# A change to a kernel

A Trainium2 kernel in Tile. Each change is traced through the code before it is run; then its result is given, and at the end why.

## The inputs

From the reference program:

~~~python
D_MODEL = 1024
BATCH = 1
SEQ = 1024
DEPTH = 2
N_MIXERS = 2
N_A = (DEPTH + N_MIXERS - 1) // N_MIXERS
N_B = DEPTH // N_MIXERS
RWKV_HEAD = 64
RWKV_HEADS = D_MODEL // RWKV_HEAD
D_DECAY_LORA = max(32, int(round(1.8 * D_MODEL ** 0.5 / 32)) * 32)
D_AAA_LORA = max(32, int(round(1.8 * D_MODEL ** 0.5 / 32)) * 32)
D_MV_LORA = max(32, int(round(1.3 * D_MODEL ** 0.5 / 32)) * 32)
D_GATE_LORA = max(32, int(round(0.6 * D_MODEL ** 0.8 / 32)) * 32)
GN_EPS = RWKV_HEAD * 1e-5
ATT_HEADS = 16
ATT_HEAD_DIM = D_MODEL // ATT_HEADS
KV_LATENT = 128
IDX_HEADS = 8
IDX_DIM = 64
TOPK_MAX = 256
TOPK_DIV = 4
Q_BLOCK = 128
DSA_PROJ = ATT_HEADS * ATT_HEAD_DIM + KV_LATENT + IDX_HEADS * IDX_DIM + IDX_DIM + IDX_HEADS
REL_BUCKETS = 32
REL_MAX_DIST = 128
FFN_HIDDEN = -(-8 * D_MODEL // (3 * 256)) * 256
DEEPNORM_ALPHA = (2 * DEPTH) ** 0.25
DEEPNORM_BETA = (8 * DEPTH) ** -0.25
LN_EPS = 1e-5
kernel_name = 'hybrid_rwkv7_dsa_deepnorm_adaln'
~~~

The reference program's inputs, by name, type and shape:

~~~text
x: float32 [1, 1024, 1024]
c: float32 [1, 1024]
ada_w: float32 [2, 1024, 6144]
ada_b: float32 [2, 6144]
ln_g: float32 [2, 2, 1024]
ln_b: float32 [2, 2, 1024]
ffn_w_in: float32 [2, 1024, 5632]
ffn_w_out: float32 [2, 2816, 1024]
rwkv_mu: float32 [1, 6, 1024]
rwkv_w_rkv: float32 [1, 3, 1024, 1024]
rwkv_w0: float32 [1, 1024]
rwkv_w1: float32 [1, 1024, 64]
rwkv_w2: float32 [1, 64, 1024]
rwkv_a0: float32 [1, 1024]
rwkv_a1: float32 [1, 1024, 64]
rwkv_a2: float32 [1, 64, 1024]
rwkv_v0: float32 [0, 1024]
rwkv_v1: float32 [0, 1024, 32]
rwkv_v2: float32 [0, 32, 1024]
rwkv_g1: float32 [1, 1024, 160]
rwkv_g2: float32 [1, 160, 1024]
rwkv_k_k: float32 [1, 1024]
rwkv_k_a: float32 [1, 1024]
rwkv_r_k: float32 [1, 16, 64]
rwkv_lnx_g: float32 [1, 1024]
rwkv_lnx_b: float32 [1, 1024]
rwkv_w_out: float32 [1, 1024, 1024]
dsa_w_in: float32 [1, 1024, 1736]
dsa_kv_norm: float32 [1, 128]
dsa_w_uk: float32 [1, 16, 64, 128]
dsa_w_uv: float32 [1, 16, 128, 64]
dsa_w_out: float32 [1, 1024, 1024]
rel_bias: float32 [32, 16]
~~~

## The kernel

This version passes the check below. Parts that the changes do not touch are left out, as marked.

~~~python
import math
from contextlib import ExitStack
import numpy as np
import concourse.bass as bass
import concourse.tile as tile
from concourse import mybir
from concourse._compat import with_exitstack
F32 = mybir.dt.float32
F32R = mybir.dt.float32r
BF16 = mybir.dt.bfloat16
I32 = mybir.dt.int32
I16 = mybir.dt.int16
AF = mybir.ActivationFunctionType
OP = mybir.AluOpType
AX = mybir.AxisListType
PSUM = bass.MemoryType.PSUM
P = 128
T = 1024
D = 1024
KT = D // P
HN = 512
NTT = HN // P
FH = 2816
FT = FH // P
KAPPA = math.exp(-0.5)
ALPHA = 4.0 ** 0.25
LN_EPS = 1e-5
GN_EPS = 64e-5
RMS_EPS = 1e-6
# ... lines 30 to 42 stand in the diff
            a[64 * e:64 * e + 64, C_SEL + ft * 32 + (ft // 4) * 2 + e] = 1.0
    s, t = p % 64, np.arange(64)
    for e in range(2):
        krow = (p // 64) != e
        a[:, C_M + e * 128:C_M + e * 128 + 64] = (s[:, None] < t[None, :]) & krow[:, None]
        a[:, C_M + e * 128 + 64:C_M + e * 128 + 128] = s[:, None] <= t[None, :]
    a[:, C_M64:C_M64 + 64] = s[:, None] > t[None, :]
    a[:, C_RST:C_RST + 64] = (t != 0)[None, :]
    a[:, C_CS:C_CS + P] = np.where(p[None, :] <= p[:, None], 0.0, LOWEST)
    a[:, C_CN:C_CN + P] = np.where(p[None, :] <= p[:, None], 0.0, NEG)
    a[0:P:32, C_E4] = 1.0
    oh = np.zeros((32, 384), np.float32)
    for i in range(384):
        n = 255 - i
        if 0 <= n <= 127:
# ... lines 58 to 62 left out
            oh[31, i] -= 1.0
    return a, oh
def dap(ap, off, dims):
    return bass.AP(tensor=ap.tensor, offset=ap.offset + off, ap=[list(d) for d in dims])
@with_exitstack
def trunk(ctx, tc, a, out):
    nc = tc.nc
    S = ctx.enter_context
    def pool(st, name, bufs=1, space=None):
        kw = {} if space is None else {"space": space}
        return st.enter_context(tc.tile_pool(name=name, bufs=bufs, reuse_waits="tile", **kw))
    cp = pool(ctx, "const")
    wp = pool(ctx, "w")
    cur = []
    def banks(st, name, **bufs):
        cur.append((pool(st, name, space=PSUM), bufs))
        st.callback(cur.pop)
    def psx(tag):
# ... lines 81 to 87 stand in the diff
    G = nc.gpsimd
    dma = nc.sync.dma_start
    def act(o, i, f=AF.Identity, **kw):
        return A.activation(o, i, f, **kw)
    def sub(eng, lo, x, hi):
        eng.tensor_tensor(lo, x, hi.bitcast(F32), op=OP.subtract)
    def hilo(hi, lo, x, eng=G):
        V.tensor_scalar(hi, x, 1.0, None, op0=OP.mult)
        sub(eng, lo, x, hi)
    def gmul(o, x, y):
        G.tensor_tensor(o, x, y, op=OP.mult)
# ... lines 99 to 105 stand in the diff
    modf = cp.tile([P, 2, 48], F32, name="modf")
    sa = ExitStack()
    banks(sa, "psA", t=2, u=1, g=2, l=3)
    with ExitStack() as st:
        p0 = pool(st, "p0")
        r1 = p0.tile([P, P], F32, name="r1")
        r2 = p0.tile([P, P], F32, name="r2")
        r3 = p0.tile([P, P], F32, name="r3")
        n = 0
        for nm in ("rwkv_mu", "rwkv_w0", "rwkv_a0", "rwkv_k_k", "rwkv_k_a", "rwkv_r_k", "rwkv_lnx_g", "rwkv_lnx_b"):
            k = 48 if nm == "rwkv_mu" else 8
            dma(r1[n:n + k, :], dap(a[nm], 0, [[P, k], [1, P]]))
            n += k
        dma(r2[0:32, :], dap(a["ln_g"], 0, [[P, 32], [1, P]]))
        dma(r2[32:64, :], dap(a["ln_b"], 0, [[P, 32], [1, P]]))
        dma(r2[64:112, :], dap(a["ada_b"], 0, [[P, 48], [1, P]]))
        dma(r3[0:48, :], dap(a["ada_b"], 6 * D, [[P, 48], [1, P]]))
# ... lines 123 to 126 left out
        pt = pst()
# ... lines 128 to 147 left out
    low = [V, V, G]
    def wst():
        return wp.tile([P, 1024], F32, tag="wst", bufs=3, name="wst")
    def split(st, n=1024, step=512):
        hi, lo = [], []
        for c in range(0, n, step):
            m = min(step, n - c)
            h_ = wp.tile([P, 512], F32R, tag="whi", bufs=6, name="whi")
            l_ = wp.tile([P, 512], F32R, tag="wlo", bufs=6, name="wlo")
# ... lines 157 to 159 left out
            hi.append(h_)
            lo.append(l_)
        return hi, lo
    def wcols(w, off, ld, ncol=P):
        st = wst()
        dma(st[:, :KT * ncol].rearrange("p (k n) -> p k n", n=ncol), dap(w, off, [[ld, P], [P * ld, KT], [1, ncol]]))
        kp = 512 // ncol
        hi, lo = split(st, KT * ncol, kp * ncol)
        v = lambda t: [t[k // kp][:, k % kp * ncol:k % kp * ncol + ncol] for k in range(KT)]
        return v(hi), v(lo)
    def wrows(w, k0, nk, col, ld):
        st = wst()
        dma(st[:, :nk * 512].rearrange("p (k n) -> p k n", n=512),
            dap(w, k0 * P * ld + col, [[ld, P], [P * ld, nk], [1, 512]]))
        hi, lo = split(st, nk * 512)
        return hi, lo
    def mm3(o, lh, ll, rh, rl, first, last):
# ... lines 177 to 187 stand in the diff
        for j in range(j0, j1):
            o = psx("l")
            for k2 in range(4):
                st = stage()
                dma(st.rearrange("p (k n) -> p k n", n=512),
                    dap(a["ada_w"], l * D * 6 * D + 2 * k2 * P * 6 * D + j * 512, [[6 * D, P], [P * 6 * D, 2], [1, 512]]))
                for i in range(2):
                    k = 2 * k2 + i
                    q = 32 * (k % 4)
                    mm(o[q:q + 32, :], csr[:, k, :], st[:, i * 512:i * 512 + 512], start=k < 4, stop=k >= 4,
                       skip_group_check=True)
                if k2 < 3:
                    yield
            pm = tmp()
            A.copy(pm, o)
            mp = pst()
            for i in range(4):
                mm(mp[:, i:i + 1], pm[:, i * P:(i + 1) * P], e4, start=i == 0, stop=True, skip_group_check=True)
            V.tensor_tensor(modf[:, l, j * 4:j * 4 + 4], mp[:, 0:4], adb[l][:, j * 4:j * 4 + 4], op=OP.add)
            yield
    def take(gen, n=1000):
# ... lines 209 to 214 stand in the diff
            st = stage()
            dma(st.rearrange("p (k n) -> p k n", n=512),
                dap(a["ada_w"], l * D * 6 * D + 2 * k2 * P * 6 * D + j * 512, [[6 * D, P], [P * 6 * D, 2], [1, 512]]))
            for i in range(2):
                k = 2 * k2 + i
                if k == 0:
                    V.tensor_scalar(acc, st[:, 0:512], csr[:, 0, 0:1], None, op0=OP.mult)
                else:
                    V.scalar_tensor_tensor(acc, st[:, i * 512:i * 512 + 512], csr[:, k, 0:1], acc, op0=OP.mult, op1=OP.add)
        mp = pst()
        for i in range(4):
            mm(mp[:, i:i + 1], acc[:, i * P:(i + 1) * P], ones, start=i == 0, stop=True, skip_group_check=True)
        V.tensor_tensor(modf[:, l, j * 4:j * 4 + 4], mp[:, 0:4], adb[l][:, j * 4:j * 4 + 4], op=OP.add)
    def ada_done(l, tmp):
        pt = pst()
        nc.tensor.transpose(pt[:48, :P], modf[:, l, :], ident)
# ... lines 231 to 233 left out
    hsc = cp.tile([P, 4, 8], F32, name="hsc")
    hbi = cp.tile([P, 4, 8], F32, name="hbi")
    def hin_vec(l, s):
# ... lines 237 to 242 left out
        else:
            pl, p_s = (i - 1) // 2, (i - 1) % 2
# ... lines 245 to 247 left out
    BW = 384
    bsd = tc.dram_tile([16, P * (BW + 1)], F32, name="bsd")
    def bias_table():
        st = wst()
# ... lines 252 to 258 left out
    with ExitStack() as st:
        ta = pool(st, "ada0")
        take(ada(0, 0, 4, lambda: ta.tile([P, D], F32, tag="ast", bufs=12, name="ast"),
# ... lines 262 to 294 left out
    def rwkv_head(hf, p1, res):
        h = [p1.tile([P, 513], F32, tag="h", bufs=8, name="h") for _ in range(KT)]
        for ft in range(KT):
# ... lines 298 to 301 left out
        for tt in range(NTT):
            xt = wst()
            dma(xt, a["x"][0, hf * HN + tt * P:hf * HN + tt * P + P, :])
            for q in range(2):
                pt = pst()
# ... lines 307 to 325 left out
        ga = lr().rearrange("p (k n) -> p k n", n=128)
# ... lines 327 to 330 left out
        for ft in range(KT):
# ... lines 332 to 342 left out
        for src, r0, n in ((pg, 0, 128), (pg2, 128, 32)):
# ... lines 344 to 351 left out
    def rwkv_proj(hf, p1, head, between):
# ... lines 353 to 355 left out
        def mix2(m):
            hi, lo = [], []
            for ft in range(KT):
                t = mix(m, ft)
                hi.append(p1.tile([P, HN], F32R, tag="xs", bufs=20, name="xs"))
# ... lines 361 to 391 left out
        xh, xl = mix2(1)
# ... lines 393 to 395 left out
        for ft in range(KT):
# ... lines 397 to 405 left out
        xh, xl = mix2(2)
# ... lines 407 to 416 left out
        for ft in range(KT):
# ... lines 418 to 430 left out
            at = tmp("sp", 4)
# ... lines 432 to 439 left out
            k2 = tmp("sp", 4)
# ... lines 441 to 443 left out
            for e in range(2):
                r0 = 64 * e
# ... lines 446 to 452 left out
        xh, xl = mix2(0)
        ss = psu()
        for ft in range(KT):
# ... lines 456 to 463 left out
            mm(ss[q:q + 32, :], cst[:, C_SEL + ft * 32:C_SEL + ft * 32 + 32], rk, start=ft < 4, stop=ft >= 4,
               skip_group_check=True)
# ... lines 466 to 480 left out
                t_ = tp.tile([P, 256], F32, tag="tt", bufs=1, name="tt")
# ... lines 482 to 500 left out
        for lh in (n1, t1):
# ... lines 502 to 514 left out
        for hf in range(2):
            dma(dap(tsd[hf], 32 * 64, [[4096, P], [64, 32], [1, 32]]), zz.rearrange("p (a b) -> p a b", b=32))
    with ExitStack() as st:
        tpA = pool(st, "tinvA")
        p1 = pool(st, "proj")
        heads = [[], []]
# ... lines 521 to 531 left out
        def between1(i):
            if i < 8:
                take(ti[0], 9)
                take(ad, 2)
            elif i == 8:
                take(ad)
                ada_done(0, tmp_)
                hin_vec(0, 1)
            elif i < 16:
                take(ti[1], 9)
                if i % 2 == 0:
                    tinv_merge(0, (i - 10) // 2, tpA)
            else:
                take(ti[1])
                tinv_merge(0, 3, tpA)
        take(hg[0])
        rwkv_proj(0, p1, heads[0], between0)
        take(hg[1])
# ... lines 550 to 556 stand in the diff
    def hint():
        return hp.tile([P, HN], F32R, tag="hin", bufs=16, name="hin")
    def ln_tiles(l, s, big):
        g = gbp.tile([P, D], F32, tag="G", name="G")
        dma(g, dap(modd[l], (24 * s + 16) * P, [[0, P], [1, D]]))
        if 2 * l + s == 0:
            return g, None, None
        i = 2 * l + s - 1
        lg, lb = big(), big()
        dma(lg, dap(a["ln_g"], i * D, [[0, P], [1, D]]))
        dma(lb, dap(a["ln_b"], i * D, [[0, P], [1, D]]))
        V.tensor_scalar(lg, lg, ALPHA, None, op0=OP.mult)
        V.tensor_scalar(lb, lb, ALPHA, None, op0=OP.mult)
        return g, lg, lb
    def resid(l, s, hf, tt, lnt, r=None):
        held = r is not None
        if not held:
            r = rz.tile([P, D], F32, tag="R", bufs=4, name="R")
        i = 2 * l + s
        if i == 0:
            dma(r, a["x"][0, hf * HN + tt * P:hf * HN + tt * P + P, :])
            V.tensor_scalar(r, r, ALPHA, None, op0=OP.mult)
        else:
            if not held:
                dma(r, zd[i - 1][hf][tt * P:tt * P + P, :])
            G.tensor_tensor(r, r, lnt[1], op=OP.mult)
            G.tensor_tensor(r, r, lnt[2], op=OP.add)
        return r
    def evac_y(r, o, n, lnt, tp):
        t = tp()
        V.scalar_tensor_tensor(t, lnt[0][:, n * 512:n * 512 + 512], 1.0, o, op0=OP.add, op1=OP.mult)
        V.tensor_tensor(r[:, n * 512:n * 512 + 512], r[:, n * 512:n * 512 + 512], t, op=OP.add)
    def layernorm(l, s, hf, tt, r, tp):
        st6 = tp.tile([P, 2, 6], F32, tag="st6", bufs=2, name="st6")
        for n in range(2):
            V.bn_stats(st6[:, n, :], r[:, n * 512:n * 512 + 512])
        mv = tp.tile([P, 4], F32, tag="mv", bufs=2, name="mv")
        V.bn_aggr(mv[:, 0:2], st6)
        V.tensor_scalar(mv[:, 1:2], mv[:, 1:2], LN_EPS, None, op0=OP.add)
        G.tensor_tensor(mv[:, 2:3], mv[:, 1:2], mhalf[:, 0:1], op=OP.pow)
        V.scalar_tensor_tensor(mv[:, 3:4], mv[:, 0:1], -1.0, mv[:, 2:3], op0=OP.mult, op1=OP.mult)
        act(r, r, scale=mv[:, 2:3], bias=mv[:, 3:4])
        i = 2 * l + s
        if i == 2:
            pass
        elif i < 3:
            dma(zd[i][hf][tt * P:tt * P + P, :], r)
        else:
            V.tensor_tensor(r, r, fin[0], op=OP.mult)
            V.tensor_tensor(r, r, fin[1], op=OP.add)
            dma(out[0, hf * HN + tt * P:hf * HN + tt * P + P, :], r)
    fin = []
    def out_proj(w, l, s, hf, xh, xl, tp, big, yt):
        lnt = ln_tiles(l, s, big)
        rr = [resid(l, s, hf, tt, lnt) for tt in range(NTT)]
        for n in range(2):
            o = quad()
            for k2 in range(KT // 2):
                wh, wl = wrows(w, 2 * k2, 2, n * 512, D)
                for tt in range(NTT):
                    for i in range(2):
                        k = 2 * k2 + i
                        mm3(o[tt], xh[k][:, tt * P:tt * P + P], xl[k][:, tt * P:tt * P + P], wh[i], wl[i],
                            k == 0, k == KT - 1)
            for tt in range(NTT):
                evac_y(rr[tt], o[tt], n, lnt, yt)
        for tt in range(NTT):
            layernorm(l, s, hf, tt, rr[tt], tp)
        return rr
    with ExitStack() as st:
# ... lines 627 to 636 left out
        s_cur = p2.tile([P, KT, 64], F32, tag="S", bufs=2, name="S")
# ... lines 638 to 649 left out
        def pre_chunk(hf, c):
# ... lines 651 to 672 left out
            for p in range(KT):
                for e in range(2):
                    r0 = 64 * (1 - e)
                    mm(o[r0:r0 + 64, p * 64:p * 64 + 64], cv[:, p, :], cst[:, C_CEN + 64 * e:C_CEN + 64 * e + 64],
                       start=True, stop=True)
            for e in range(2):
                r0 = 64 * (1 - e)
                A.copy(w_[r0:r0 + 64, e].rearrange("p a i -> p (a i)"), o[r0:r0 + 64, :])
            return g1, bk
        def chain_chunk(hf, c, s_cur, g1, bk, yq, ss):
            (cbk, cv, car), tt_, w_ = ct[c % 2], ttp[c % 2], uv[c % 2]
            z = psu()
            for p in range(KT):
                for e in range(2):
                    r0 = 64 * e
# ... lines 688 to 705 left out
                s_new = p2.tile([P, KT, 64], F32, tag="S", bufs=2, name="S")
# ... lines 707 to 721 left out
            mm(ss[32 * c4:32 * c4 + 32, :], cst[:, C_SEL:C_SEL + 32], sq.rearrange("p a t -> p (a t)"), start=True, stop=True,
               skip_group_check=True)
            return s_new
        def post_q(hf, q, yq, ss, oh, ol):
# ... lines 726 to 745 left out
            for ft in range(KT):
# ... lines 747 to 749 left out
                rb = p2.tile([P, 4, 64], F32, tag="rb", bufs=2, name="rb")
# ... lines 751 to 761 left out
                A.copy(oh[ft][:, t0:t0 + 256], r2)
                V.tensor_tensor(ol[ft][:, t0:t0 + 256], r2, oh[ft][:, t0:t0 + 256].bitcast(F32), op=OP.subtract)
        pend = []
        pre = pre_chunk(0, 0)
        for hf in range(2):
            oh = [hint() for _ in range(KT)]
            ol = [hint() for _ in range(KT)]
            for q in range(2):
                yq = p2.tile([P, KT, 256], F32, tag="yq", bufs=2, name="yq")
                ss = psu()
                for c in range(4 * q, 4 * q + 4):
                    s_cur = chain_chunk(hf, c, s_cur, *pre, yq, ss)
                    gc = hf * 8 + c + 1
                    if gc < 16:
                        pre = pre_chunk(gc // 8, gc % 8)
                    if 2 <= gc < 6:
                        tinv_merge(1, gc - 2, p2)
# ... lines 779 to 784 stand in the diff
    def hin_prep(i, hf, zt=None):
        if zt is None:
            zt = []
            for tt in range(NTT):
                zt.append(big())
                dma(zt[tt], zd[i - 1][hf][tt * P:tt * P + P, :])
        hi, lo = [], []
        for ft in range(KT):
            pt = pst()
            for tt in range(NTT):
                nc.tensor.transpose(pt[:, tt * P:tt * P + P], zt[tt][:, ft * P:ft * P + P], ident)
            t = bp.tile([P, HN], F32, tag="hf32", bufs=2, name="hf32")
            hi.append(hint())
            lo.append(hint())
            act(hi[ft], pt, scale=hsc[:, i, ft:ft + 1], bias=hbi[:, i, ft:ft + 1])
# ... lines 800 to 826 stand in the diff
                        if l == 0 and hf == 1 and j < 4 and j % 2 == 0:
                            ada_v(1, 10 + j // 2, big, yt)
                        if l == 0 and hf == 1 and j == 6:
                            ada_done(1, yt)
                            hin_vec(1, 0)
                            hin_vec(1, 1)
                    if g == 0:
                        lnt = ln_tiles(l, 1, big)
# ... lines 835 to 865 stand in the diff
        ckvh = ak.tile([P, 8, P], F32R, name="ckvh")
        ckvl = ak.tile([P, 8, P], F32R, name="ckvl")
        ckh = ak.tile([P, T], F32R, name="ckh")
        ckl = ak.tile([P, T], F32R, name="ckl")
        msk = {}
        for b in range(2, 8):
            msk[b] = ak.tile([P, (b + 1) * P], F32, name=f"sc{b}")
        msk[0] = cst[:, C_CN:C_CN + P]
        msk[1] = ak.tile([P, 256], F32, name="mk1")
        V.memset(msk[1][:, 0:128], 0.0)
        V.tensor_copy(msk[1][:, 128:256], cst[:, C_CN:C_CN + P])
        def dsa_proj(hf, tp, kih, kil, kvn, step):
            xh, xl = hin_prep(2, hf)
            dt = lambda: tp.tile([P, HN], F32, tag="dt", bufs=3, name="dt")
            sl_ = slice(hf * HN, hf * HN + HN)
            o = proj_fm(win, 1664, LDW, xh, xl, 72)
# ... lines 882 to 888 left out
            pt = pst()
# ... lines 890 to 892 left out
            V.tensor_copy(wix, pt[:, 0:32])
            qi = []
            for i in range(4):
                o = proj_fm(win, 1152 + i * P, LDW, xh, xl)
                h_ = tp.tile([P, HN], F32R, tag="qi", bufs=8, name="qi")
                l_ = tp.tile([P, HN], F32R, tag="qi", bufs=8, name="qi")
                A.copy(h_, o)
                V.tensor_tensor(l_, o, h_.bitcast(F32), op=OP.subtract)
                qi.append((h_, l_))
            for b in range(hf * 4, hf * 4 + 4):
                if b < 2:
                    continue
                n = (b + 1) * P
                tl = slice((b - hf * 4) * P, (b - hf * 4) * P + P)
                cut = [0, n] if n <= 512 else [0, n // 2, n]
                for h in range(8):
                    r0 = 64 * (h % 2)
# ... lines 910 to 916 stand in the diff
                        if h == 0:
                            e_ = min(s1, n - P)
                            V.tensor_scalar(msk[b][:, s0:e_], rl[:, :e_ - s0], wcol, None, op0=OP.mult)
                            if s1 == n:
                                V.scalar_tensor_tensor(msk[b][:, n - P:n], rl[:, n - P - s0:n - s0], wcol,
                                                       cst[:, C_CS:C_CS + P], op0=OP.mult, op1=OP.add)
                        else:
                            V.scalar_tensor_tensor(msk[b][:, s0:s1], rl[:, :s1 - s0], wcol, msk[b][:, s0:s1], op0=OP.mult, op1=OP.add)
            o = proj_fm(win, 1024, LDW, xh, xl)
            raw = dt()
            A.copy(raw, o)
            pt = pst()
            for tt in range(NTT):
                nc.tensor.transpose(pt[:, tt * P:tt * P + P], raw[:, tt * P:tt * P + P], ident)
            st_ = tp.tile([P, 12], F32, tag="rms", bufs=2, name="rms")
            jk = tp.tile([P, P], F32, tag="jk", bufs=2, name="jk")
            for tt in range(NTT):
# ... lines 934 to 943 left out
            pt = pst()
# ... lines 945 to 954 left out
        def topk(hf):
# ... lines 956 to 960 left out
            gate = yield
            k16 = []
            room = 0
            for b in bl:
# ... lines 965 to 970 left out
                i_ = big().bitcast(I32)[:, :w]
# ... lines 972 to 979 left out
            for bit in range(31, -1, -1):
# ... lines 981 to 998 left out
                gate = yield
            tofloat(key)
            for i, b in enumerate(bl):
                w = (b + 1) * P
                th = fl.bitcast(F32)[:, i:i + 1]
                V.tensor_scalar(jb[:, :w], msk[b], th, 0.0, op0=OP.is_gt, op1=OP.add, accum_out=ct_[:, i:i + 1])
                V.tensor_scalar(ct_[:, i:i + 1], ct_[:, i:i + 1], -1.0, float(TOPK), op0=OP.mult, op1=OP.add)
                eq = big()
                V.tensor_scalar(eq[:, :w], msk[b], th, None, op0=OP.is_equal)
                V.tensor_tensor_scan(eq[:, :w], eq[:, :w], eq[:, :w], 0.0, op0=OP.add, op1=OP.max)
                V.tensor_scalar(eq[:, :w], eq[:, :w], ct_[:, i:i + 1], None, op0=OP.is_le)
                V.scalar_tensor_tensor(eq[:, :w], msk[b], th, eq[:, :w], op0=OP.is_equal, op1=OP.mult)
                V.scalar_tensor_tensor(msk[b], msk[b], th, eq[:, :w], op0=OP.is_gt, op1=OP.add)
                V.tensor_scalar(msk[b], msk[b], -1.0, -NEG, op0=OP.add, op1=OP.mult)
            yield
        def hook(gen, per=1):
            next(gen)
            def step(gate):
                for _ in range(per):
                    try:
                        gen.send(gate)
# ... lines 1020 to 1138 stand in the diff
def kernel(**inputs):
    import concourse.bacc as _bacc
    import concourse.tile as _tile
    from concourse.bass_utils import run_bass_kernel_spmd as _run
    nc = _bacc.Bacc("TRN2", target_bir_lowering=False, num_devices=1)
    arrays, args = {}, {}
    for name in _INS:
        arrays[name] = np.ascontiguousarray(inputs[name])
    arrays["cst"], arrays["onehot"] = constants()
    named = {}
    for name, v in arrays.items():
        named[f"in_{name}_dram"] = v
        args[name] = nc.dram_tensor(f"in_{name}_dram", v.shape, mybir.dt.from_np(v.dtype), kind="ExternalInput").ap()
    out = nc.dram_tensor("out_0_dram", (1, T, D), F32, kind="ExternalOutput").ap()
# ... lines 1153 to 1156 left out
~~~

## The check

Each version is built for the chip and then run in the instruction-level simulator with its race detector on. The run must end, and the outputs must be finite and agree with the reference within bounds. A version can fail by a data race, a semaphore race, a deadlock, NaN or inf, wrong values, a read of memory that it has not written, or a refusal by the build. The simulator fills memory that was never written with NaN and refuses most reads of bytes that still belong to an earlier tile. Tile gives a tile its slot at its first write; tiles of one tag take their slots in the order in which the code first writes them, while other ready work may be reordered; a deadlock over slots is found when the kernel is built.

## Change 1, to the kernel above

~~~diff
--- before.py
+++ after.py
@@ -30,13 +30,12 @@
 NEG = -1.0e30
 LOWEST = -3.0e38
 TOPK = 256
-C_ID, C_J, C_CEN, C_SEL, C_M, C_M64, C_RST, C_CS, C_CN, C_E4 = 0, 128, 256, 384, 640, 896, 960, 1024, 1152, 1280
-C_ALL = 1281
+C_ID, C_CEN, C_SEL, C_M, C_M64, C_RST, C_CS, C_CN, C_E4 = 0, 128, 256, 512, 768, 832, 896, 1024, 1152
+C_ALL = 1153
 def constants():
     a = np.zeros((P, C_ALL), np.float32)
     p = np.arange(P)
     a[:, C_ID:C_ID + P] = np.eye(P)
-    a[:, C_J:C_J + P] = np.eye(P)[::-1]
     a[:, C_CEN:C_CEN + P] = np.eye(P) - (p[:, None] // 64 == p[None, :] // 64) / 64.0
     for ft in range(KT):
         for e in range(2):
@@ -81,7 +80,7 @@
         p, bufs = cur[-1]
         return p.tile([P, 512], F32, tag=tag, bufs=bufs[tag], name="ps" + tag)
     psg, pst, psu = (lambda: psx("g")), (lambda: psx("t")), (lambda: psx("u"))
-    quad = lambda: [psg(), psg(), psg(), psx("x")]
+    quad = lambda: [psg(), psg(), psg() if cur[-1][1]["g"] > 2 else psx("x"), psx("x")]
     mm = nc.tensor.matmul
     V = nc.vector
     A = nc.scalar
@@ -99,7 +98,6 @@
     cst = cp.tile([P, C_ALL], F32, name="cst")
     dma(cst, a["cst"])
     ident = cst[:, C_ID:C_ID + P]
-    jrev = cst[:, C_J:C_J + P]
     e4 = cst[:, C_E4:C_E4 + 1]
     NV1, NV2 = 104, 112
     vf = cp.tile([P, NV1 + NV2 + 48], F32, name="vf")
@@ -177,11 +175,12 @@
         mm(o, lh, rh, start=first, stop=False)
         mm(o, lh, rl, start=False, stop=False)
         mm(o, ll, rh, start=False, stop=last)
-    def proj_fm(w, off, ld, xhi, xlo, ncol=P):
+    bank = ["g"]
+    def proj_fm(w, off, ld, xhi, xlo, ncol=P, c=slice(0, 512)):
         wh, wl = wcols(w, off, ld, ncol)
-        o = psg()
+        o = psx(bank[0])
         for k in range(KT):
-            mm3(o[:ncol, :], wh[k], wl[k], xhi[k], xlo[k], k == 0, k == KT - 1)
+            mm3(o[:ncol, c], wh[k], wl[k], xhi[k][:, c], xlo[k][:, c], k == 0, k == KT - 1)
         return o
     modd = [tc.dram_tile([48, P], F32, name=f"modd{l}") for l in range(2)]
     def ada(l, j0, j1, stage, tmp):
@@ -209,6 +208,16 @@
         for _ in range(n):
             if next(gen, gen) is gen:
                 return
+    es = [slice(0, 64), slice(64, 128)]
+    def weave(ga, na, gb, nb):
+        ia = ib = 0
+        while ga or gb:
+            if ga and (not gb or ia * nb <= ib * na):
+                ia += 1
+                ga = None if next(ga, ga) is ga else ga
+            else:
+                ib += 1
+                gb = None if next(gb, gb) is gb else gb
     def ada_v(l, j, stage, tmp):
         acc = tmp()
         for k2 in range(4):
@@ -550,7 +559,8 @@
         rwkv_proj(1, p1, heads[1], between1)
     sa.close()
     low[:] = [V]
-    banks(ctx, "psB", t=2, u=2, g=3, x=1)
+    sb = ExitStack()
+    banks(sb, "psB", t=2, u=2, g=3, x=1)
     rz = pool(ctx, "rz")
     gbp = pool(ctx, "gb")
     hp = pool(ctx, "hin")
@@ -779,6 +789,9 @@
                 post_q(hf, q, yq, ss, oh, ol)
             out_proj(a["rwkv_w_out"], 0, 0, hf, oh, ol, p2, None,
                      lambda: p2.tile([P, 512], F32, tag="yt", bufs=2, name="yt"))
+    sb.close()
+    bank[0] = "u"
+    banks(ctx, "psC", t=2, u=2, g=2, x=2)
     bp = pool(ctx, "big")
     def big():
         return bp.tile([P, D], F32, tag="z4", bufs=8, name="z4")
@@ -800,27 +813,69 @@
             V.tensor_scalar(t, pt, hsc[:, i, ft:ft + 1], hbi[:, i, ft:ft + 1], op0=OP.mult, op1=OP.add)
             V.tensor_tensor(lo[ft], t, hi[ft].bitcast(F32), op=OP.subtract)
         return hi, lo
+    def hin_pair(i, q, zt, hi, lo):
+        for f0 in range(0, KT, 2):
+            pt = pst()
+            for f in range(2):
+                for j in range(2):
+                    nc.tensor.transpose(pt[:, (2 * f + j) * P:(2 * f + j + 1) * P], zt[2 * q + j][:, (f0 + f) * P:(f0 + f + 1) * P], ident)
+            for f in range(2):
+                ft, c, o = f0 + f, slice(q * 256, q * 256 + 256), pt[:, f * 256:f * 256 + 256]
+                t = bp.tile([P, HN], F32, tag="hf32", bufs=2, name="hf32")[:, 0:256]
+                act(hi[ft][:, c], o, scale=hsc[:, i, ft:ft + 1], bias=hbi[:, i, ft:ft + 1])
+                V.tensor_scalar(t, o, hsc[:, i, ft:ft + 1], hbi[:, i, ft:ft + 1], op0=OP.mult, op1=OP.add)
+                V.tensor_tensor(lo[ft][:, c], t, hi[ft][:, c].bitcast(F32), op=OP.subtract)
+    def out_pair(w, l, s, hf, q, xh, xl, lnt, rr, tp):
+        c = [slice(q * 256 + i * P, q * 256 + i * P + P) for i in range(2)]
+        for n in range(2):
+            o = [psx("x"), psx("x")]
+            for k2 in range(KT // 2):
+                wh, wl = wrows(w, 2 * k2, 2, n * 512, D)
+                for i in range(2):
+                    for j in range(2):
+                        k = 2 * k2 + j
+                        mm3(o[i], xh[k][:, c[i]], xl[k][:, c[i]], wh[j], wl[j], k == 0, k == KT - 1)
+                yield
+            for i in range(2):
+                evac_y(rr[2 * q + i], o[i], n, lnt, lambda: tp.tile([P, 512], F32, tag="yt", bufs=2, name="yt"))
+        for i in range(2):
+            layernorm(l, s, hf, 2 * q + i, rr[2 * q + i], tp)
+        yield
     FG = ((0, 8), (8, 15), (15, 22))
-    def ffn(l, hfs, zt=None, step=lambda gate: None):
+    NPAIR = 5
+    def ffn(l, hfs, zt=None, step=lambda gate: None, x=None):
         with ExitStack() as st:
             tp = pool(st, f"ffn{l}{hfs[0]}")
             yt = lambda: tp.tile([P, 512], F32, tag="yt", bufs=2, name="yt")
-            x = hin_prep(2 * l + 1, hfs[0], zt)
             win, wo = a["ffn_w_in"], a["ffn_w_out"]
             bi, bo_ = l * D * 2 * FH, l * FH * D
+            pairs = x is not None
+            if not pairs:
+                x = hin_prep(2 * l + 1, hfs[0], zt)
+            def gate_up(j, c, h_, l_):
+                og = proj_fm(win, bi + j * P, 2 * FH, *x, c=c)
+                sl = tp.tile([P, HN], F32, tag="sl", bufs=2, name="sl")
+                act(sl[:, c], og[:, c], AF.Silu)
+                ou = proj_fm(win, bi + FH + j * P, 2 * FH, *x, c=c)
+                V.tensor_tensor(sl[:, c], sl[:, c], ou[:, c], op=OP.mult)
+                hilo(h_[:, c], l_[:, c], sl[:, c], V if low[0] is G else G)
             for hf in hfs:
-                xh, xl = x
                 for g, (j0, j1) in enumerate(FG):
                     hh, hl = [], []
-                    for j in range(j0, j1):
-                        og = proj_fm(win, bi + j * P, 2 * FH, xh, xl)
-                        sl = tp.tile([P, HN], F32, tag="sl", bufs=2, name="sl")
-                        act(sl, og, AF.Silu)
-                        ou = proj_fm(win, bi + FH + j * P, 2 * FH, xh, xl)
-                        V.tensor_tensor(sl, sl, ou, op=OP.mult)
-                        hh.append(tp.tile([P, HN], F32R, tag="hid", bufs=16, name="hid"))
-                        hl.append(tp.tile([P, HN], F32R, tag="hid", bufs=16, name="hid"))
-                        hilo(hh[-1], hl[-1], sl, V if low[0] is G else G)
+                    hid = lambda: tp.tile([P, HN], F32R, tag="hid", bufs=16, name="hid")
+                    if g == 0 and pairs:
+                        for q in range(2):
+                            hin_pair(2 * l + 1, q, zt, *x)
+                            for j in range(NPAIR):
+                                if q == 0:
+                                    hh.append(hid())
+                                    hl.append(hid())
+                                gate_up(j, slice(q * 256, q * 256 + 256), hh[j], hl[j])
+                                step(hl[j])
+                    for j in range(j0 + len(hh), j1):
+                        hh.append(hid())
+                        hl.append(hid())
+                        gate_up(j, slice(0, HN), hh[-1], hl[-1])
                         step(hl[-1])
                         if l == 0 and hf == 0 and j < 20 and j % 2 == 0:
                             ada_v(1, j // 2, big, yt)
@@ -835,31 +890,36 @@
                         rr = [resid(l, 1, hf, tt, lnt, zt and zt[tt]) for tt in range(NTT)]
                     if g == 2 and hf != hfs[-1]:
                         x = hin_prep(2 * l + 1, hf + 1)
-                    for n in range(2):
-                        o = quad()
+                    for tt2, n in ([(None, 0), (None, 1)] if g < 2 or l == 0 else [(0, 0), (0, 1), (1, 0), (1, 1)]):
+                        tts = range(NTT) if tt2 is None else range(2 * tt2, 2 * tt2 + 2)
+                        o = quad() if tt2 is None else [psx("gx"[n]) for _ in range(2)]
                         for k2 in range(0, j1 - j0, 2):
                             nk = min(2, j1 - j0 - k2)
                             wh, wl = wrows(wo, j0 + k2, nk, bo_ + n * 512, D)
                             step(wl[0])
-                            for tt in range(NTT):
+                            for i_, tt in enumerate(tts):
                                 for i in range(nk):
                                     k = k2 + i
-                                    mm3(o[tt], hh[k][:, tt * P:tt * P + P], hl[k][:, tt * P:tt * P + P],
+                                    mm3(o[i_], hh[k][:, tt * P:tt * P + P], hl[k][:, tt * P:tt * P + P],
                                         wh[i], wl[i], k == 0, k == j1 - j0 - 1)
-                        for tt in range(NTT):
-                            evac_y(rr[tt], o[tt], n, lnt, yt)
-                if l == 1:
-                    fin.clear()
-                    for nm in ("ln_g", "ln_b"):
-                        fin.append(big())
-                        dma(fin[-1], dap(a[nm], 3 * D, [[0, P], [1, D]]))
-                for tt in range(NTT):
-                    layernorm(l, 1, hf, tt, rr[tt], tp)
+                        for i_, tt in enumerate(tts):
+                            evac_y(rr[tt], o[i_], n, lnt, yt)
+                        if tt2 is not None and n == 1:
+                            if l == 1 and tt2 == 0:
+                                fin.clear()
+                                for nm in ("ln_g", "ln_b"):
+                                    fin.append(big())
+                                    dma(fin[-1], dap(a[nm], 3 * D, [[0, P], [1, D]]))
+                            for tt in tts:
+                                layernorm(l, 1, hf, tt, rr[tt], tp)
+                if l == 0:
+                    for tt in range(NTT):
+                        layernorm(l, 1, hf, tt, rr[tt], tp)
     ffn(0, (0, 1))
     LDW = 1736
     win = a["dsa_w_in"]
     qd = [tc.dram_tile([KT, P, HN], F32, name=f"qd{h}") for h in range(2)]
-    rcd = [tc.dram_tile([KT, 8, P], F32, name=f"rcd{h}") for h in range(2)]
+    rcd = [tc.dram_tile([KT, 4, P], F32, name=f"rcd{h}") for h in range(4)]
     kw = ExitStack()
     with kw:
         ak = pool(kw, "attkeep")
@@ -910,7 +970,7 @@
                     qh, ql = (q[r0:r0 + 64, tl] for q in qi[h // 2])
                     wcol = wix[:, (b - hf * 4) * 8 + h:(b - hf * 4) * 8 + h + 1]
                     for s0, s1 in zip(cut, cut[1:]):
-                        o = psg()
+                        o = psx("gu"[h % 2])
                         mm3(o[:, :s1 - s0], qh, ql, kih[r0:r0 + 64, s0:s1], kil[r0:r0 + 64, s0:s1], True, True)
                         rl = tp.tile([P, 512], F32, tag="rl", bufs=3, name="rl")
                         act(rl[:, :s1 - s0], o[:, :s1 - s0], AF.Relu)
@@ -1020,119 +1080,149 @@
                     except StopIteration:
                         return
             return step
-        def attention(hf):
+        def attention(hf, q, tp, oh, ol):
+            b0 = 4 * hf + 2 * q
+            nb = b0 + 2
+            cq = slice(q * 256, q * 256 + 256)
+            def load_q(p):
+                q_ = tp.tile([P, 256], F32, tag="at", bufs=1, name="at")
+                dma(q_, qd[hf][p][:, cq])
+                qh = tp.tile([P, 256], F32R, tag="qh", bufs=1, name="qh")
+                ql = tp.tile([P, 256], F32R, tag="ql", bufs=1, name="ql")
+                hilo(qh, ql, q_)
+                uk = tp.tile([P, P], F32, tag="uk", bufs=1, name="uk")
+                dma(uk, dap(a["dsa_w_uk"], p * P * P, [[P, P], [1, P]]))
+                ukh = tp.tile([P, P], F32R, tag="ukh", bufs=1, name="ukh")
+                ukl = tp.tile([P, P], F32R, tag="ukl", bufs=1, name="ukl")
+                A.copy(ukh, uk)
+                V.tensor_tensor(ukl, uk, ukh.bitcast(F32), op=OP.subtract)
+                uvw = tp.tile([P, 2, 64], F32, tag="uvw", bufs=2, name="uvw")
+                dma(uvw, dap(a["dsa_w_uv"], 2 * p * P * 64, [[64, P], [P * 64, 2], [1, 64]]))
+                bias = tp.tile([P, 2, 256], F32, tag="bias", bufs=2, name="bias")
+                dma(bias, dap(bsd, 2 * p * P * (BW + 1) + 127, [[BW, P], [P * (BW + 1), 2], [1, 256]]))
+                sm = tp.tile([P, 8], F32, tag="sm", bufs=3, name="sm")
+                lh = tp.tile([P, HN], F32R, tag="lh", bufs=2, name="lh")
+                ll = tp.tile([P, HN], F32R, tag="ll", bufs=2, name="ll")
+                for e in range(2):
+                    o, c = psg()[:, 0:256], slice(e * 256, e * 256 + 256)
+                    mm3(o, ukh[es[e], :], ukl[es[e], :], qh[es[e], :], ql[es[e], :], True, True)
+                    act(lh[:, c], o, scale=0.125)
+                    V.scalar_tensor_tensor(ll[:, c], o, 0.125, lh[:, c].bitcast(F32), op0=OP.mult, op1=OP.subtract)
+                return lh, ll, uvw, bias, sm
+            def logits(e, lh, ll, uvw, bias, sm):
+                lgs = []
+                for bi in range(2):
+                    b = b0 + bi
+                    n = (b + 1) * P
+                    w = min(256, n)
+                    tl = slice(e * 256 + bi * P, e * 256 + bi * P + P)
+                    mb = tp.tile([P, 256], F32, tag="mb", bufs=3, name="mb")
+                    G.tensor_tensor(mb[:, 256 - w:], msk[b][:, n - w:n], bias[:, e, 256 - w:], op=OP.add)
+                    lg = big()
+                    mx = tp.tile([P, 4], F32, tag="mx", bufs=8, name="mx")
+                    cut = [0, n] if n <= 512 else [0, (n + 128) // 256 * 128, n]
+                    k = 0
+                    for s0, s1 in zip(cut, cut[1:]):
+                        o = psg()
+                        mm3(o[:, :s1 - s0], lh[:, tl], ll[:, tl], ckh[:, s0:s1], ckl[:, s0:s1], True, True)
+                        m = max(s0, min(s1, n - w))
+                        for u0, u1, in_ in ((s0, m, msk[b]), (m, s1, None)):
+                            if u1 == u0:
+                                continue
+                            m_ = mb[:, 256 - (n - u0):256 - (n - u1)] if in_ is None else msk[b][:, u0:u1]
+                            V.tensor_tensor_reduce(lg[:, u0:u1], o[:, u0 - s0:u1 - s0], m_, 1.0,
+                                                   mx[:, k - 1:k] if k else LOWEST, op0=OP.add, op1=OP.max,
+                                                   accum_out=mx[:, k:k + 1])
+                            k += 1
+                    V.tensor_scalar(mx[:, 3:4], mx[:, k - 1:k], -1.0, None, op0=OP.mult)
+                    act(lg[:, :n], lg[:, :n], AF.Exp, bias=mx[:, 3:4], accum_out=sm[:, bi * 2 + e:bi * 2 + e + 1])
+                    lgs.append(lg)
+                return lgs
+            def finish(p, rb, oT):
+                rbf = rb.rearrange("p a b -> p (a b)")
+                V.tensor_tensor(rbf, rbf, oT[:, 0:256], op=OP.mult)
+                hilo(oh[p][:, cq], ol[p][:, cq], rbf)
+            heads = [(p, e) for p in range(KT) for e in range(2)]
+            ld = load_q(0)
+            lg_n, end = logits(0, *ld), None
+            for p, e in heads:
+                lgs, (lh, ll, uvw, bias, sm) = lg_n, ld
+                if e == 0:
+                    lg_n = logits(1, *ld)
+                elif p < KT - 1:
+                    ld = load_q(p + 1)
+                    lg_n = logits(0, *ld)
+                if e == 0:
+                    ola = psu()
+                oe = ola[:, e * 256:e * 256 + 256]
+                for s in range(0, nb, 2):
+                    n = 512 if s < nb - 2 else 384
+                    pt = pst()
+                    for j in range(n // P):
+                        ks, bi = (s + j // 2, j % 2) if j < 2 or n == 512 else (s + 1, 1)
+                        nc.tensor.transpose(pt[:, j * P:j * P + P], lgs[bi][:, ks * P:ks * P + P], ident)
+                    ph = tp.tile([P, 512], F32R, tag="ph", bufs=2, name="ph")
+                    pl = tp.tile([P, 512], F32R, tag="pl", bufs=2, name="pl")
+                    A.copy(ph[:, :n], pt[:, :n])
+                    last = V.tensor_tensor(pl[:, :n], pt[:, :n], ph[:, :n].bitcast(F32), op=OP.subtract)
+                    for ks, u0, u1 in ((s, 0, 256), (s + 1, 256, n)):
+                        oo, kw_ = oe[:, 256 - (u1 - u0):], dict(skip_group_check=True)
+                        mm(oo, ckvh[:, ks, :], ph[:, u0:u1], start=ks == 0, stop=False, **kw_)
+                        mm(oo, ckvh[:, ks, :], pl[:, u0:u1], start=False, stop=False, **kw_)
+                        mm(oo, ckvl[:, ks, :], ph[:, u0:u1], start=False, stop=ks == nb - 1, **kw_)
+                if e == 0:
+                    if end:
+                        with tc.issue_after(last.ins):
+                            finish(*end)
+                    oT = psu()
+                ols = tp.tile([P, 256], F32, tag="ols", bufs=2, name="ols")
+                A.copy(ols, oe)
+                mm(oT[es[e], 0:256], uvw[:, e, :], ols, start=True, stop=True, skip_group_check=True)
+                if e == 1:
+                    V.reciprocal(sm[:, 4:8], sm[:, 0:4])
+                    pt = pst()
+                    nc.tensor.transpose(pt[:4, :P], sm[:, 4:8], ident)
+                    rc = tp.tile([4, P], F32, tag="rc", bufs=1, name="rc")
+                    V.tensor_copy(rc, pt[:4, :P])
+                    dma(rcd[2 * hf + q][p], rc)
+                    rb = tp.tile([P, 2, P], F32, tag="rb", name="rb")
+                    for e_ in range(2):
+                        dma(rb[es[e_]], dap(rcd[2 * hf + q], p * 4 * P + e_ * P, [[0, 64], [2 * P, 2], [1, P]]))
+                    end = p, rb, oT
+                yield
+            finish(*end)
+            yield
+        def mixer_dsa(hf):
             with ExitStack() as st:
                 tp = pool(st, f"att{hf}")
-                nb = [hf * 4 + bi + 1 for bi in range(4)]
-                at = lambda: tp.tile([P, HN], F32, tag="at", bufs=1, name="at")
-                oh, ol = [], []
-                for p in range(KT):
-                    q = at()
-                    dma(q, qd[hf][p])
-                    qh = tp.tile([P, HN], F32R, tag="qh", name="qh")
-                    ql = tp.tile([P, HN], F32R, tag="ql", name="ql")
-                    hilo(qh, ql, q)
-                    uk = tp.tile([P, P], F32, tag="uk", bufs=2, name="uk")
-                    dma(uk, dap(a["dsa_w_uk"], p * P * P, [[P, P], [1, P]]))
-                    ukh = tp.tile([P, P], F32R, tag="ukh", bufs=2, name="ukh")
-                    ukl = tp.tile([P, P], F32R, tag="ukl", bufs=2, name="ukl")
-                    A.copy(ukh, uk)
-                    V.tensor_tensor(ukl, uk, ukh.bitcast(F32), op=OP.subtract)
-                    uvw = tp.tile([P, 2, 64], F32, tag="uvw", bufs=2, name="uvw")
-                    dma(uvw, dap(a["dsa_w_uv"], 2 * p * P * 64, [[64, P], [P * 64, 2], [1, 64]]))
-                    bias = tp.tile([P, 2, 256], F32, tag="bias", bufs=2, name="bias")
-                    dma(bias, dap(bsd, 2 * p * P * (BW + 1) + 127, [[BW, P], [P * (BW + 1), 2], [1, 256]]))
-                    sm = tp.tile([P, 16], F32, tag="sm", bufs=2, name="sm")
-                    oT = psx("x")
-                    for e in range(2):
-                        r0 = 64 * e
-                        o = psg()
-                        mm3(o, ukh[r0:r0 + 64, :], ukl[r0:r0 + 64, :], qh[r0:r0 + 64, :], ql[r0:r0 + 64, :], True, True)
-                        lh = tp.tile([P, HN], F32R, tag="lh", bufs=2, name="lh")
-                        ll = tp.tile([P, HN], F32R, tag="ll", bufs=2, name="ll")
-                        act(lh, o, scale=0.125)
-                        V.scalar_tensor_tensor(ll, o, 0.125, lh.bitcast(F32), op0=OP.mult, op1=OP.subtract)
-                        lgs = []
-                        for bi in range(4):
-                            b = hf * 4 + bi
-                            n = (b + 1) * P
-                            w = min(256, n)
-                            tl = slice(bi * P, bi * P + P)
-                            mb = tp.tile([P, 256], F32, tag="mb", bufs=3, name="mb")
-                            G.tensor_tensor(mb[:, 256 - w:], msk[b][:, n - w:n], bias[:, e, 256 - w:], op=OP.add)
-                            lg = big()
-                            mx = tp.tile([P, 4], F32, tag="mx", bufs=8, name="mx")
-                            cut = [0, n] if n <= 512 else [0, (n + 128) // 256 * 128, n]
-                            k = 0
-                            for s0, s1 in zip(cut, cut[1:]):
-                                o = psg()
-                                mm3(o[:, :s1 - s0], lh[:, tl], ll[:, tl], ckh[:, s0:s1], ckl[:, s0:s1], True, True)
-                                m = max(s0, min(s1, n - w))
-                                for u0, u1, in_ in ((s0, m, msk[b]), (m, s1, None)):
-                                    if u1 == u0:
-                                        continue
-                                    m_ = mb[:, 256 - (n - u0):256 - (n - u1)] if in_ is None else msk[b][:, u0:u1]
-                                    V.tensor_tensor_reduce(lg[:, u0:u1], o[:, u0 - s0:u1 - s0], m_, 1.0,
-                                                           mx[:, k - 1:k] if k else LOWEST, op0=OP.add, op1=OP.max,
-                                                           accum_out=mx[:, k:k + 1])
-                                    k += 1
-                            V.tensor_scalar(mx[:, 3:4], mx[:, k - 1:k], -1.0, None, op0=OP.mult)
-                            act(lg[:, :n], lg[:, :n], AF.Exp, bias=mx[:, 3:4], accum_out=sm[:, bi * 2 + e:bi * 2 + e + 1])
-                            lgs.append(lg)
-                        ola = psu()
-                        for s in range(nb[3]):
-                            b0 = max(0, s - hf * 4)
-                            pt = pst()
-                            for bi in range(b0, 4):
-                                nc.tensor.transpose(pt[:, bi * P:bi * P + P], lgs[bi][:, s * P:s * P + P], ident)
-                            ph = tp.tile([P, 512], F32R, tag="ph", bufs=2, name="ph")
-                            pl = tp.tile([P, 512], F32R, tag="pl", bufs=2, name="pl")
-                            sl_ = slice(b0 * P, 512)
-                            A.copy(ph[:, sl_], pt[:, sl_])
-                            V.tensor_tensor(pl[:, sl_], pt[:, sl_], ph[:, sl_].bitcast(F32), op=OP.subtract)
-                            kw_ = dict(skip_group_check=True)
-                            mm(ola[:, sl_], ckvh[:, s, :], ph[:, sl_], start=s == 0, stop=False, **kw_)
-                            mm(ola[:, sl_], ckvh[:, s, :], pl[:, sl_], start=False, stop=False, **kw_)
-                            mm(ola[:, sl_], ckvl[:, s, :], ph[:, sl_], start=False, stop=s == nb[3] - 1, **kw_)
-                        ols = tp.tile([P, HN], F32, tag="ols", bufs=2, name="ols")
-                        A.copy(ols, ola)
-                        mm(oT[r0:r0 + 64, :], uvw[:, e, :], ols, start=True, stop=True, skip_group_check=True)
-                    V.reciprocal(sm[:, 8:16], sm[:, 0:8])
-                    pt = pst()
-                    nc.tensor.transpose(pt[:8, :P], sm[:, 8:16], ident)
-                    rc = tp.tile([8, P], F32, tag="rc", bufs=2, name="rc")
-                    V.tensor_copy(rc, pt[:8, :P])
-                    dma(rcd[hf][p], rc)
-                    rb = tp.tile([P, 4, P], F32, tag="rb", name="rb")
-                    for e in range(2):
-                        dma(rb[64 * e:64 * e + 64], dap(rcd[hf], p * 8 * P + e * P, [[0, 64], [2 * P, 4], [1, P]]))
-                    rbf = rb.rearrange("p a b -> p (a b)")
-                    V.tensor_tensor(rbf, rbf, oT, op=OP.mult)
-                    oh.append(hint())
-                    ol.append(hint())
-                    hilo(oh[p], ol[p], rbf)
-            with ExitStack() as st:
-                tp = pool(st, f"atto{hf}")
-                return out_proj(a["dsa_w_out"], 1, 0, hf, oh, ol, tp, big,
-                                lambda: tp.tile([P, 512], F32, tag="yt", bufs=2, name="yt"))
+                oh, ol = [hint() for _ in range(KT)], [hint() for _ in range(KT)]
+                take(attention(hf, 0, tp, oh, ol))
+                lnt = ln_tiles(1, 0, big)
+                rr = [resid(1, 0, hf, tt, lnt) for tt in range(NTT)]
+                out = [out_pair(a["dsa_w_out"], 1, 0, hf, q, oh, ol, lnt, rr, tp) for q in range(2)]
+                weave(attention(hf, 1, tp, oh, ol), 17, out[0], 10)
+                take(out[1])
+            return rr, (oh, ol)
         with ExitStack() as st:
             tp = pool(st, "dsaproj")
             kvn = tp.tile([P, P], F32, name="kvn")
             dma(kvn, dap(a["dsa_kv_norm"], 0, [[0, P], [1, P]]))
             kih = tp.tile([P, T], F32R, name="kih")
             kil = tp.tile([P, T], F32R, name="kil")
+            bank[0] = "x"
             tk = hook(topk(0), 2)
             dsa_proj(0, tp, kih, kil, kvn, tk)
             dsa_proj(1, tp, kih, kil, kvn, tk)
             for _ in range(17):
                 tk(msk[2])
-        zt = attention(0)
+        bank[0] = "u"
+        zt, x = mixer_dsa(0)
         tk = hook(topk(1))
         low[:] = [G]
-        ffn(1, (0,), zt, tk)
+        ffn(1, (0,), zt, tk, x)
         low[:] = [V]
-        zt = attention(1)
-    ffn(1, (1,), zt)
+        zt, x = mixer_dsa(1)
+    ffn(1, (1,), zt, x=x)
 _INS = ['x', 'c', 'ada_w', 'ada_b', 'ln_g', 'ln_b', 'ffn_w_in', 'ffn_w_out', 'rwkv_mu', 'rwkv_w_rkv', 'rwkv_w0', 'rwkv_w1',
         'rwkv_w2', 'rwkv_a0', 'rwkv_a1', 'rwkv_a2', 'rwkv_g1', 'rwkv_g2', 'rwkv_k_k', 'rwkv_k_a', 'rwkv_r_k', 'rwkv_lnx_g',
         'rwkv_lnx_b', 'rwkv_w_out', 'dsa_w_in', 'dsa_kv_norm', 'dsa_w_uk', 'dsa_w_uv', 'dsa_w_out', 'rel_bias']
~~~

### Trace

1. Hunks in order.
- Constants: `C_J` dropped, `cst` 1153 columns.
- `quad`: third tile from `x` when `g` has 2 slots.
- `jrev` removed.
- `proj_fm`: tag `bank[0]`, column slice `c`.
- `es`, `weave` added.
- `psB` moves to stack `sb`; `sb.close()`, then `psC` t=2, u=2, g=2, x=2, `bank[0]="u"`.
- `hin_pair`, `out_pair`, `gate_up`: `t`, `x`, `u`, `hf32`, `yt`, `hid`, in-place `hin` tiles.
- FFN output loop split for l=1, g=2; `fin` loaded inside.
- `rcd`: four tiles [8,4,128].
- Indexer PSUM alternates `g`, `u`.
- `attention` per 256 queries, `mixer_dsa`, new calls.

2. Constants. ID 0:128, CEN 128:256, SEL 256:512, M 512:768, M64 768:832, RST 832:896, CS 896:1024, CN 1024:1152, E4 1152. The ranges abut without overlap. No printed line uses `jrev` or `C_J`; the body of `bias_table` is left out.

3. PSUM count. `psC` is 2+2+2+2 = 8 banks, opened after `sb.close()` frees the 8 of `psB`. `sb` closes before the later SBUF pools `rz`, `gb`, `hin`; it is the only open PSUM pool, and the Trainium skill does not say anything on closing order across memories. `quad` under `psC` gives g, g, x, x: four tiles in four slots, while `og` and `ou` sit in `u`. Under `psB` it stays g, g, g, x.

4. `ffn(0)`. `pairs` is false, `hh` is empty, so the loop runs j0..j1 at full width. Does `gate_up` see the wrong `x`? It reads the enclosing name, and `x = hin_prep(2 * l + 1, hf + 1)` comes after the j loop of g=2, so the new value is first used by hf=1.

5. Transposes in `attention`. Are unwritten logits read? hf=0, q=0: b0=0, nb=2, s=0, n=384. j=0 gives (ks 0, bi 0), j=1 (0,1), j=2 (1,1). `lgs[0]` has 128 columns written and is read at 0:128; `lgs[1]` has 256. hf=1, q=1: b0=6, nb=8. s=4 has n=512: (4,0),(4,1),(5,0),(5,1). s=6: (6,0),(6,1),(7,1). `lgs[0]` holds 896 columns, highest read 768:896. `ph[:, :n]` is read up to n. Every read lands on written columns.

6. Accumulation in `ola`. ks=0 with `start=True` writes all of `oe` (256 columns); later ks add; the last one, u 256:384, goes to `oe[:, 128:]`, the bi=1 queries. For e=1, `oe` is columns 256:512 of the same bank. The Trainium skill, "PSUM — Partial Sum Buffer", states that a first matmul clears the written-bits of the whole bank but not the data, and breaks only a group still open. The e=0 group has all its matmuls issued earlier, and that page states that matmuls complete in program order. `A.copy(ols, oe)` and the e=1 matmuls are two engines on one bank of one tile, which Tile serializes. Both heads keep their sums.

7. Row tiles. `ukh[es[e], :]` uses rows 0:64 and 64:128; each e calls `psg()` afresh, so the two row tiles write different live tiles. The indexer puts even heads in `g`, odd in `u`. `oT[es[e], 0:256]` are column tiles in different quadrants, each with its own start, and `finish` reads `oT[:, 0:256]`, exactly what both wrote.

8. Slots of `u` (2). Order of first writes: ola(0), oT(0), ola(1), oT(1). ola(1) needs ola(0), freed by the `ols` copy at (0,1). oT(1) needs oT(0), freed by `finish(0)`, coded just before `oT = psu()`. `finish` is queued behind `last`, which needs only `pt`, `ph` and the logits; none of these needs oT(1). `out_pair` uses `x` only. The q=1 generator starts after the trailing `finish(*end)` of q=0. No cycle forms. What `last.ins` and `issue_after` do inside the builder is not printed.

9. Prefetch tags. At (p,1) the tuple is unpacked before `ld = load_q(p + 1)`, so `uvw` and `sm` still belong to p. `uvw` has 2 slots and two generations live; `bias`, `lh`, `ll` have 2 slots and, in code order, one generation live. `at`, `qh`, `ql`, `uk*` have 1 slot and die inside `load_q`. `rb` (1 slot) is written at (p,1), consumed at (p+1,0), rewritten at (p+1,1). `z4`: 2 current plus 2 prefetched `lg`, plus `lg`/`lb` of `ln_tiles` until `resid`: 6 of 8.

10. Softmax sums. `sm` columns bi*2+e = 0..3 are written by `logits(0)` and `logits(1)`, both coded before the reciprocal at (p,1). `rc` row r = bi*2+e. The read has offset p*512 + e_*128, step 256, count 2: rows e_ and 2+e_, that is bi 0 and 1, matching `oT` columns. Last trip p=7, e_=1: 3584+128+256+127 = 4095, the last element of [8,4,128].

11. `weave`. `attention` yields 17 times; `out_pair` yields 4+4+1 times and the tenth call ends it. `out[0]` reads `oh[k][:, 0:256]`, all written by q=0, and `rr[0:2]`, made by `resid` beforehand. `out[1]` runs after the weave. The name `out` is local to `mixer_dsa`, so `layernorm` still sees the kernel output. `G` (1 slot) and `R` (4 slots) are freed by the previous `ffn`, which is complete in code order.

12. In-place `x`. The 16 `hin` slots hold `oh`, `ol`. `hin_pair` overwrites columns q*256.. after `out_pair` q has read them; these are accesses of one tile, ordered by Tile. It reads `zt[2q+j]` after `layernorm` (i=2 normalizes in place) and before `resid` scales it after the j loop. `pt` column (2f+j)*128 matches `pt[:, f*256:f*256+256]`. `hid`: 5 pairs, then `range(5, 8)` adds 3, 16 tiles in 16 slots; each of the first 5 gets both halves before the output matmuls.

13. The gate. At q=0, `step(hl[j])` passes a tile with only columns 0:256 written. How `topk` uses `gate` is left out, so no finding rests on it. Step count for `topk(1)`: 10+3+8, 7+8, 7+16 = 59, up from 46, so its tail still runs before `mixer_dsa(1)` reads `msk[4..7]`.

14. FFN l=1, g=2. (0,0) takes g, g; (0,1) x, x; then `fin` loads and `layernorm` for tiles 0,1, both halves evacuated. (1,0), (1,1) repeat for tiles 2,3 with the same `fin`. All four output tiles are stored.

15. SBUF and engines. The `att` pool sums to about 36 KiB with `yt`, against about 40 KiB before. GpSimd touches only `mb`, `msk`, `bias`, `rbf` and `hin`/`hid` tiles, all in SBUF. Each new VectorE instruction has at most one PSUM input.

16. Weighing. No fault follows from the printed lines. The riskiest new access is the e=1 `start=ks == 0` matmul into the shared `ola` bank, closed by `oe = ola[:, e * 256:e * 256 + 256]` with e=0 finished first. Open items are the half-written gate, `last.ins` and the closing order of `sb`. The version is expected to pass.

Verdict before the run: it passes the check (chance of passing: 77 in 100).

### Result

The version passed the check.

## Why change 1 passed

A near version failed with a data race:

~~~text
PsumBankConflict: PSUM bank conflict (core 0): PE WRITE(psg_17660) and the earlier PE WRITE(psg_17660) both use PSUM bank 4, partitions 0-31, and nothing orders them: the earlier instruction is PE instruction #9170 and engine PE is only synchronized with PE instructions through #9167. PSUM collision: two Tensor Engine matmuls from different row tiles (stationary operands at SBUF partitions 0 and 64, tiling mode 64x128) write the same PSUM bank quadrant (partitions 0-127 and 0-127) without ordering. The PE array runs different row tiles of one tiling mode concurrently; on trn2 this is NRT error 1004 (PSUM_COLLISION) at 4 or more fp32 columns per matmul and silently wrong sums at 1-2 columns.
[cut]
~~~

From that version to this one:

~~~diff
--- before.py
+++ after.py
@@ -1102,11 +1102,11 @@
                 dma(bias, dap(bsd, 2 * p * P * (BW + 1) + 127, [[BW, P], [P * (BW + 1), 2], [1, 256]]))
                 sm = tp.tile([P, 8], F32, tag="sm", bufs=3, name="sm")
-                o = psg()
-                for e in range(2):
-                    mm3(o[:, e * 256:e * 256 + 256], ukh[es[e], :], ukl[es[e], :], qh[es[e], :], ql[es[e], :], True, True)
                 lh = tp.tile([P, HN], F32R, tag="lh", bufs=2, name="lh")
                 ll = tp.tile([P, HN], F32R, tag="ll", bufs=2, name="ll")
-                act(lh, o, scale=0.125)
-                V.scalar_tensor_tensor(ll, o, 0.125, lh.bitcast(F32), op0=OP.mult, op1=OP.subtract)
+                for e in range(2):
+                    o, c = psg()[:, 0:256], slice(e * 256, e * 256 + 256)
+                    mm3(o, ukh[es[e], :], ukl[es[e], :], qh[es[e], :], ql[es[e], :], True, True)
+                    act(lh[:, c], o, scale=0.125)
+                    V.scalar_tensor_tensor(ll[:, c], o, 0.125, lh[:, c].bitcast(F32), op0=OP.mult, op1=OP.subtract)
                 return lh, ll, uvw, bias, sm
             def logits(e, lh, ll, uvw, bias, sm):
~~~

The tightest place is `load_q`. Its `mm3` calls take the stationary operands `ukh[es[e], :]` and `ukl[es[e], :]`, 64 partitions starting at 0 for e=0 and at 64 for e=1. These are two row tiles, each writing all 128 output partitions.

The rule is in the Trainium skill, "PSUM — Partial Sum Buffer", and the message states it too: different row tiles of one tiling mode must not write one bank and quadrant without ordering; here they did so at disjoint columns.

The near version took `o = psg()` once and wrote `o[:, e * 256:e * 256 + 256]`. Both row tiles therefore hit one tile, `psg_17660` in bank 4, and PE was synchronized only through #9167 while #9170 was the earlier write. The pair is an e=0 and an e=1 matmul of that loop: both writes name one tile, the partitions 0 and 64 and the mode 64x128 match, and these are the only lines in which the two versions differ.

This version has `o, c = psg()[:, 0:256], slice(e * 256, e * 256 + 256)` inside the e loop. A `[P, 512]` fp32 tile fills a whole bank, so the two tiles do not share a bank while both are live, and a reused slot waits for the reads of its earlier tile (`act` and `scalar_tensor_tensor` here, `tensor_tensor_reduce` for a tile of `logits`). The kernel before the change was protected the same way, by `o = psg()` inside its e loop. A run on the chip: not run.

The trace in hindsight. Step 7 decided it: "each e calls `psg()` afresh". Step 16 ranked `ola` as the riskiest access, while the near fault lay in `load_q`.

Step 8, "needs only `pt`, `ph` and the logits": `last` also needs one of the 2 `pl` slots, freed by earlier matmuls into `ola`; no cycle follows.

Step 15, "GpSimd touches only `mb`, `msk`, `bias`, `rbf` and `hin`/`hid` tiles": it also touches `q_`, `qh`, `ql`, `sl`, `r`, `lnt[1]`, `lnt[2]`, `mv` and `mhalf`, none in PSUM among the printed lines.

Steps 2 and 13 rested on left-out lines, step 8 on what `last.ins` and `issue_after` do inside the builder. The pass settles, for the build and the simulator, the half-written gate, `last.ins` and the closing order of `sb`.

To carry over. When a change narrows matmul outputs so that two fit in one PSUM tile, check the start partition of each stationary operand: matmuls from different row tiles (0 and 64 here) of one tiling mode that write the same bank and quadrant need separate PSUM tiles or ordering between them, even at disjoint columns.
